# A change to a kernel

A Trainium2 kernel in Tile for eight cores. Each change is traced through the code before it is run; then its result is given, and at the end why.

## The inputs

From the reference program:

~~~python
D_MODEL = 1024
BATCH = 1
SEQ = 1024
DEPTH = 1
D_A = 2 * D_MODEL
CHUNK = 128
G_A = D_A // 128
N_HEADS_B = 8
HEAD_DIM_B = 128
D_B = N_HEADS_B * HEAD_DIM_B
PATTERNS = ((128, 1), (512, 4), (2048, 16))
N_SIDE = 64
BLK = 64
NEG = -1e30
EPS = 1e-6
SPLIT_WIDTHS = (D_A, D_A, D_A, D_B, D_B, D_B, D_B, D_MODEL, D_MODEL)
N_IN = sum(SPLIT_WIDTHS)
SPLIT_OFFS = tuple(int(o) for o in np.cumsum(SPLIT_WIDTHS)[:-1])
kernel_name = "hybrid_gmlp_dilated_attn_encoder"
_first_inputs = setup_float32
_narrow_inputs = setup_float32
_drawn_inputs = setup_float32
def setup_float32(seed: int = 0) -> dict:
    key = jax.random.key(0)
    ks = jax.random.split(key, 14)
    f32 = jnp.float32
    nrm = lambda k, shape, scale: jax.random.normal(k, shape, f32) * scale
    return {
        "x": jax.random.normal(ks[0], (BATCH, SEQ, D_MODEL), f32),
        "w_in": nrm(ks[1], (DEPTH, D_MODEL, N_IN), D_MODEL ** -0.5),
        "b_gate": nrm(ks[2], (DEPTH, 2 * D_MODEL), 0.02),
        "g_pre": 1.0 + nrm(ks[3], (DEPTH, D_MODEL), 0.02),
        "g_post": 1.0 + nrm(ks[4], (DEPTH, D_MODEL), 0.02),
        "sgu_ln_g": 1.0 + nrm(ks[5], (DEPTH, D_A), 0.02),
        "sgu_ln_b": nrm(ks[6], (DEPTH, D_A), 0.02),
        "w_spatial": nrm(ks[7], (DEPTH, G_A, CHUNK, CHUNK), CHUNK ** -0.5),
        "b_spatial": 1.0 + nrm(ks[8], (DEPTH, G_A, CHUNK), 0.1),
        "w_proj_a": nrm(ks[9], (DEPTH, D_A, D_MODEL), D_A ** -0.5),
        "w_proj_b": nrm(ks[10], (DEPTH, D_B, D_MODEL), D_B ** -0.5),
        "w_out": nrm(ks[11], (DEPTH, D_MODEL, D_MODEL), D_MODEL ** -0.5),
    }
def setup_float32(seed=0):
    import zlib
    import numpy as np
    out = dict(_first_inputs(seed))
    spreads = {}
    factors = {}
    for name, (base, spread) in spreads.items():
        noise = np.random.default_rng([zlib.crc32(name.encode()), seed]).standard_normal(out[name].shape)
        drawn = base * np.exp(spread * noise) if base else spread * noise
        out[name] = __import__('jax').numpy.asarray(drawn.astype(out[name].dtype))
    for name, factor in factors.items():
        out[name] = (out[name] * factor).astype(out[name].dtype)
    return out
def setup_float32(seed=0):
    out = dict(_narrow_inputs(seed))
    wider = {'b_gate': 11.25, 'g_post': 4.57, 'sgu_ln_g': 6.56, 'sgu_ln_b': 6.38}
    for name, times in wider.items():
        mean = out[name].mean()
        out[name] = (mean + times * (out[name] - mean)).astype(out[name].dtype)
    return out
def setup_float32(seed=0):
    import zlib
    import numpy as np
    out = dict(_drawn_inputs(seed))
    spreads = {}
    factors = {}
    for name, (base, spread) in spreads.items():
        noise = np.random.default_rng([zlib.crc32(name.encode()), seed]).standard_normal(out[name].shape)
        drawn = base * np.exp(spread * noise) if base else spread * noise
        out[name] = __import__('jax').numpy.asarray(drawn.astype(out[name].dtype))
    for name, factor in factors.items():
        out[name] = (out[name] * factor).astype(out[name].dtype)
    return out
def setup_inputs():
    return {k: jnp.asarray(v).astype(jnp.bfloat16) for k, v in setup_float32(0).items()}
~~~

## The kernel

This version passes the check below.

~~~python
import numpy as np
import concourse.bass as bass
from concourse import mybir
from concourse.kernels.custom_comms.operand import DstId, remote_transfer
from concourse.libnrt import (
    PhysicalAddress,
    get_dma_mask_from_physical,
    logical_to_physical_core_id,
)
from concourse.kernels.custom_comms.mesh import (
    tile_mesh_allgather_device,
    tile_mesh_alltoall_device,
)
BF = mybir.dt.bfloat16
F32 = mybir.dt.float32
AF = mybir.ActivationFunctionType
OP = mybir.AluOpType
GROUPS = [list(range(8))]
D, S, NH = 1024, 1024, 8
DA = 2048
EPS = 1e-6
NTB = 480
TW = 3 * 256 + NTB
ET = mybir.EngineType
def input_shard_spec():
    a8 = ("core_a", "core_b", "hbm")
    return {
        "x": (None, a8, None),
        "b_gate": (None, a8),
        "sgu_ln_g": (None, a8),
        "sgu_ln_b": (None, a8),
        "w_spatial": (None, a8, None, None),
        "b_spatial": (None, a8, None),
    }
def bias_tables():
    row = np.arange(128)
    tq = (4 * (row % 32) + row // 32)[:, None]
    w = np.arange(256)[None, :]
    d = np.abs(w - 64 - tq)
    n = np.abs(np.arange(NTB)[None, :] - 224 - (row % 32)[:, None])
    cnt = (n <= 64).astype(np.float64) + (n % 4 == 0)
    out = np.empty((NH, 128, TW), np.float32)
    for h in range(NH):
        slope = 2.0 ** (-8.0 * (h + 1) / NH)
        for v, ok in enumerate((w >= 64, w >= 0, w < 192)):
            out[h, :, 256 * v:256 * (v + 1)] = np.where((d <= 64) & ok, -slope * d, -1e30)
        out[h, :, 768:] = np.where(cnt > 0, -slope * 4 * n + np.log(np.maximum(cnt, 1)), -1e30)
    return out
def rank0_route(arm):
    rank = arm.logical % 8
    dst = logical_to_physical_core_id(arm.logical - rank, arm.node_id_4, trn_type="TRN2")
    pa = PhysicalAddress.from_phys(dst)
    return rank, pa.rid, pa.pnc, get_dma_mask_from_physical(arm.pa.phys, dst)
def kernel(tc, ins, outs):
    nc = tc.nc
    V, A, P, T, SP = nc.vector, nc.scalar, nc.gpsimd, nc.tensor, nc.sync
    x = ins["x"][0]
    w_in = ins["w_in"][0]
    out = outs[0][0]
    tabs = nc.inline_tensor(bias_tables(), name="attn_bias")
    pairs = nc.inline_tensor(np.tile(np.eye(32, dtype=np.float32) / D, (4, 4)), name="pairs")
    pid = nc.partition_id()
    with (
        tc.sbuf_pool(name="c", bufs=1) as c,
        tc.sbuf_pool(name="w2", bufs=2) as w2,
        tc.sbuf_pool(name="w3", bufs=3) as w3,
        tc.psum_pool(name="mm", bufs=4) as pm,
        tc.psum_pool(name="ps", bufs=4) as pss,
        tc.manual_schedule(engines={ET.PE, ET.Activation, ET.DVE, ET.SP}),
    ):
        xs = [c.tile([128, 512], BF, name=f"xs{i}") for i in range(2)]
        SP.dma_start(xs[0][:], x[:, 0:512])
        A.dma_start(xs[1][:], x[:, 512:1024])
        g8 = c.tile([8, 128], BF, name="g8")
        SP.dma_start(g8[:], ins["g_pre"][0].rearrange("(k p) -> k p", k=8))
        A.preload_act_table_set("natural_log_exp_and_others")
        wi = w_in.rearrange("(k p) n -> p k n", p=128)
        def wload(name, off, width, **kw):
            t = c.tile([128, 8, width], BF, name=name, **kw)
            SP.dma_start(t[:], wi[:, :, bass.ds(pid * width + off, width)])
            return t
        w_u = wload("w_u", 0, 256)
        wpa, wpbs, wos = [], [], []
        def late(lst, name, tag, shape, src, hook=False):
            t = c.tile(shape, BF, name=name, tag=tag)
            if hook:
                V.memset(t[:, 0, 0:1], 0.0)
            SP.dma_start(t[:], src)
            lst.append(t)
        def ld_pa(i):
            late(wpa, f"wpa{i}", f"wpa{i}", [128, 4, 1024],
                 ins["w_proj_a"][0].rearrange("(k p) n -> p k n", p=128)[:, 4 * i:4 * i + 4, :], i == 0)
        def ld_pb(i):
            late(wpbs, f"wpb{i}", f"wpb{i}", [128, 2, 1024],
                 ins["w_proj_b"][0].rearrange("(k p) n -> p k n", p=128)[:, 2 * i:2 * i + 2, :])
        def ld_o():
            t = c.tile([128, 8, 1024], BF, name="wo", tag="xTr")
            for i in range(2):
                ks = slice(4 * i, 4 * i + 4)
                SP.dma_start(t[:, ks], ins["w_out"][0].rearrange("(k p) n -> p k n", p=128)[:, ks, :])
                wos.append(t[:, ks])
        ones = c.tile([128, 128], F32, name="ones")
        V.memset(ones[:], 1.0)
        idb = c.tile([128, 128], BF, name="idb")
        P.affine_select(idb[:], ones[:], [[-1, 128]], OP.is_equal, 0.0, base=0, channel_multiplier=1)
        zero = c.tile([128, 512], BF, name="zero")
        V.memset(zero[:], 0.0)
        eps4 = c.tile([128, 1], F32, name="eps4")
        V.memset(eps4[:], 4 * EPS)
        pw = pm.tile([128, 512], F32, name="mm")
        def warm(n):
            for i in range(n):
                T.matmul(pw[:], zero[:, 0:128], zero[:], start=True, stop=True)
        warm(3)
        xt = c.tile([128, 8, 8, 8, 16], BF, name="xt", tag="xall")
        xTr = c.tile([128, 8, 1024], BF, name="xTr", tag="xTr")
        xTw = c.tile([128, 8, 1088], BF, name="xT")
        xT = xTw[:, :, 0:1024]
        vg = c.tile([128, 8, 256], BF, name="vg")
        vb = c.tile([128, 8, 128], BF, name="vb")
        st = c.tile([128, 8, 2], F32, name="st")
        ss = c.tile([128, 3], F32, name="ss")
        junk = c.tile([128, 1024], BF, name="junk", tag="ya")
        A.activation(junk[:, 0:512], xs[0][:], AF.Square, scale=D ** -0.5, accum_out=ss[:, 0:1])
        V.tensor_tensor_reduce(junk[:, 512:1024], xs[1][:], xs[1][:], 1.0 / D, EPS, OP.mult, OP.add, ss[:, 1:2])
        pt = pss.tile([128, 8, 128], BF, name="big")
        for k in range(4):
            T.transpose(pt[:, k, :], xs[0][:, 128 * k:128 * (k + 1)], idb[:])
        pg = pss.tile([128, 8], BF, name="big")
        T.transpose(pg[:], g8[:], idb[0:8, 0:8])
        gcol = c.tile([128, 8], BF, name="gcol")
        V.tensor_copy(gcol[:], pg[:])
        for k in range(4):
            T.transpose(pt[:, 4 + k, :], xs[1][:, 128 * k:128 * (k + 1)], idb[:])
        A.activation(ss[:, 2:3], ss[:, 0:1], AF.Ln, bias=ss[:, 1:2])
        A.activation(ss[:, 2:3], ss[:, 2:3], AF.Exp, scale=-0.5)
        xrs = []
        dgr = c.tile([128, 128], F32, name="dgr")
        for o, n in ((0, 1), (1, 1), (2, 2), (4, 4)):
            xr = c.tile([128, n, 8, 16], BF, name=f"xr{o}")
            V.tensor_tensor(
                xr[:].rearrange("p i k t -> p k i t"),
                pt[:, :, 16 * o:16 * (o + n)].rearrange("p k (i t) -> p k i t", t=16),
                gcol[:].unsqueeze(2).unsqueeze(3).broadcast_to([128, 8, n, 16]), OP.mult,
            )
            xrs += [xr[:, i] for i in range(n)]
            if o == 2:
                V.tensor_scalar(dgr[:], idb[:], ss[:, 2:3], None, OP.mult)
        warm(3)
        pr_ = pss.tile([128, 128], F32, name="big")
        T.matmul(pr_[:], ones[:], dgr[:], start=True, stop=True)
        rrow = c.tile([128, 128], F32, name="rrow")
        A.copy(rrow[:], pr_[:])
        A.preload_act_table_set("gelu_apprx_tanh_and_others")
        warm(1)
        rall = c.tile([128, 8, 128], F32, name="rall", tag="f4")
        rc = c.tile([128, 8, 1], F32, name="rc")
        sends = [(xt[:, i], xt[:, i].rearrange("p r k t -> p r (k t)"), xrs[i].rearrange("p k t -> p (k t)")) for i in range(8)]
        sends[6:6] = [(rall[:], rall[:], rrow[:])]
        sends[8:8] = [(rc[:], rc[:], ss[:, 2:3])]
        with tc.collective(replica_groups=GROUPS, shared_outs=[xt[:], rall[:], rc[:]], sems=len(sends)) as cc:
            incs = [
                cc.remote_dma_broadcast_einops(dst, src, remote_sem=cc.sems[i], repeat="R p f -> S p R f")
                for i, (_, dst, src) in enumerate(sends)
            ]
            for i, (got, _, _) in enumerate(sends):
                cc.wait_inc(cc.sems[i], incs[i], acquire=[got])
        def spread(i):
            V.tensor_copy(xTr[:].rearrange("p k (r i t) -> p i r k t", r=8, i=8)[:, i], xt[:, i])
        def scale(eng, b):
            ts = slice(128 * b, 128 * (b + 1))
            eng.tensor_tensor(xTw[:, :, ts], xTr[:, :, ts], rall[:, b, :].unsqueeze(1).broadcast_to([128, 8, 128]), OP.mult)
        for i in range(5):
            spread(i)
        w_va = c.tile([128, 8, 256], BF, name="w_va")
        V.memset(w_va[:, 0, 0:1], 0.0)
        for ks in (slice(0, 4), slice(4, 8)):
            SP.dma_start(w_va[:, ks, :], wi[:, ks, bass.ds(pid * 256 + DA, 256)])
        w_qk = c.tile([128, 2, 8, 128], BF, name="w_qk")
        w_vz = c.tile([128, 2, 8, 128], BF, name="w_vz")
        w_q, w_k, w_vb, w_zb = w_qk[:, 0], w_qk[:, 1], w_vz[:, 0], w_vz[:, 1]
        def hload(t, o):
            SP.dma_start(t, wi[:, :, bass.ds(pid * 128 + 3 * DA + 1024 * o, 128)])
        hload(w_k, 1)
        hload(w_q, 0)
        hload(w_vb, 2)
        bias = c.tile([128, TW], F32, name="bias")
        SP.dma_start(bias[:], tabs[bass.ds(pid, 1), :, :].rearrange("o p x -> (o p) x"))
        w_z = wload("w_z", 2 * DA, 256)
        hload(w_zb, 3)
        w_g = wload("w_g", 3 * DA + 4 * 1024, 256)
        ws = c.tile([128, 2, 128], BF, name="ws")
        SP.dma_start(ws[:], ins["w_spatial"][0].rearrange("g p q -> p g q"))
        bs = c.tile([128, 2, 128], BF, name="bs")
        SP.dma_start(bs[:], ins["b_spatial"][0:1, :, :].broadcast_to([128, 2, 128]))
        lng = c.tile([128, 256], BF, name="lng")
        SP.dma_start(lng[:], ins["sgu_ln_g"][0:1, :].broadcast_to([128, 256]))
        lnb = c.tile([128, 256], BF, name="lnb")
        SP.dma_start(lnb[:], ins["sgu_ln_b"][0:1, :].broadcast_to([128, 256]))
        bg = c.tile([128, 2], BF, name="bg")
        SP.dma_start(bg[:], ins["b_gate"][0].rearrange("(m p) -> p m", p=128), allow_slow_non_contiguous=True)
        gpost = c.tile([128, 256], BF, name="gpost")
        xown = c.tile([128, 4, 256], BF, name="xown")
        xo = x.rearrange("(c p) f -> p c f", c=4)
        for d in range(4):
            SP.dma_start(gpost[32 * d:32 * (d + 1), :], ins["g_post"][0:1, 256 * d:256 * (d + 1)].broadcast_to([32, 256]))
            SP.dma_start(xown[32 * d:32 * (d + 1), :, :], xo[:, :, 256 * d:256 * (d + 1)])
        pm2 = c.tile([128, 128], F32, name="pm2")
        SP.dma_start(pm2[:], pairs[:, :])
        uz = c.tile([128, 2, 1024], BF, name="uz")
        zb = c.tile([128, 1024], BF, name="zb")
        for h in range(2):
            pu = [pm.tile([128, 4, 128], F32, name="mm") for m in range(2)]
            for q in range(4):
                i = 4 * h + q
                for m in range(2):
                    for k in range(8):
                        T.matmul(pu[m][:, q, :], w_u[:, k, 128 * m:128 * (m + 1)], xt[:, i, :, k, :],
                                 start=(q + k == 0), stop=(k == 7), skip_group_check=True)
            for m in range(2):
                um = w2.tile([128, 4, 8, 16], F32, name="um", tag="sb")
                V.tensor_tensor(
                    um[:], pu[m][:].rearrange("p i (r t) -> p i r t", t=16),
                    rall[:].rearrange("p r (i t) -> p i r t", i=8)[:, 4 * h:4 * h + 4], OP.mult,
                )
                A.activation(
                    uz[:, m, :].rearrange("p (r i t) -> p i r t", r=8, i=8)[:, 4 * h:4 * h + 4], um[:], AF.Gelu_apprx_tanh,
                )
            if h == 0:
                for i in range(5, 8):
                    spread(i)
        for b in range(5):
            scale(V, b)
        for b in range(5, 8):
            scale(P, b)
        V.tensor_copy(xTw[:, :, 1024:1088], xTw[:, :, 0:64])
        for i in range(4):
            pv = pm.tile([128, 2, 256], F32, name="mm")
            for q, ks in ((0, 0), (1, 0), (0, 4), (1, 4)):
                b = 2 * i + q
                for k in range(ks, ks + 4):
                    T.matmul(pv[:, q, :], xTr[:, k, 128 * b:128 * (b + 1)], w_va[:, k, :],
                             start=(q + k == 0), stop=(k == 7), skip_group_check=True)
            for b in (2 * i, 2 * i + 1):
                A.activation(vg[:, b, :], pv[:, b % 2, :], AF.Gelu_apprx_tanh, scale=rc[:, b, :])
                s6 = w2.tile([128, 6], F32, name="s6")
                V.bn_stats(s6[:], vg[:, b, :])
                V.bn_aggr(st[:, b, :], s6[:])
        bgh = c.tile([128, 2], F32, name="bgh")
        P.tensor_scalar(bgh[:], bg[:], 0.5, None, OP.mult)
        m2 = c.tile([128, 8], F32, name="m2")
        V.tensor_tensor(m2[:], st[:, :, 0], st[:, :, 0], OP.mult)
        V.tensor_tensor(st[:, :, 1], st[:, :, 1], m2[:], OP.add)
        sta = c.tile([128, 8, 16], F32, name="sta")
        tile_mesh_allgather_device(
            tc, sta[:], st[:].rearrange("p b s -> p (b s)"), "R p f -> S p R f", replica_groups=GROUPS
        )
        for i in range(4):
            ld_pa(i)
        def proj(w, m, h):
            p = pm.tile([128, 512], F32, name="mm")
            for k in range(8):
                T.matmul(p[:], w[:, k, 128 * m:128 * (m + 1)], xT[:, k, 512 * h:512 * (h + 1)], start=(k == 0), stop=(k == 7))
            return p
        qT = c.tile([128, 8, 4, 32], BF, name="qT")
        kT = c.tile([128, 1152], BF, name="kT")
        kc = c.tile([128, 4, 256], BF, name="kc")
        V.memset(kT[:, 0:64], 0.0)
        V.memset(kT[:, 1088:1152], 0.0)
        for h in range(2):
            p = proj(w_k, 0, h)
            A.copy(kT[:, 64 + 512 * h:64 + 512 * (h + 1)], p[:])
            V.tensor_copy(kc[:, :, 128 * h:128 * (h + 1)], p[:].rearrange("e (n r) -> e r n", r=4))
        for h in range(2):
            p = proj(w_q, 0, h)
            A.mul(qT[:, 4 * h:4 * h + 4, :, :], p[:].rearrange("e (b n r) -> e b r n", b=4, r=4), 128 ** -0.5)
        wsT = c.tile([128, 2, 128], BF, name="wsT")
        for g in range(2):
            p = pss.tile([128, 128], BF, name="big")
            T.transpose(p[:], ws[:, g, :], idb[:])
            A.mul(wsT[:, g, :], p[:], 0.5)
        V.tensor_scalar(bs[:], bs[:], 0.5, None, OP.mult)
        sum2 = c.tile([128, 16], F32, name="sum2")
        V.tensor_reduce(sum2[:], sta[:].rearrange("p r f -> p f r"), axis=mybir.AxisListType.X, op=OP.add)
        V.tensor_scalar(sum2[:], sum2[:], 0.125, None, OP.mult)
        mv = sum2[:].rearrange("p (b s) -> p b s", s=2)
        var = c.tile([128, 8], F32, name="var")
        V.tensor_tensor(var[:], mv[:, :, 0], mv[:, :, 0], OP.mult)
        V.tensor_tensor(var[:], mv[:, :, 1], var[:], OP.subtract)
        V.tensor_scalar(var[:], var[:], 0.0, EPS, OP.max, OP.add)
        rstd = c.tile([128, 8], F32, name="rstd")
        A.preload_act_table_set("natural_log_exp_and_others")
        A.activation(rstd[:], var[:], AF.Ln)
        A.activation(rstd[:], rstd[:], AF.Exp, scale=-0.5)
        for b in range(8):
            P.tensor_scalar(vg[:, b, :], vg[:, b, :], mv[:, b, 0:1], rstd[:, b:b + 1], OP.subtract, OP.mult)
        P.tensor_tensor(vg[:], vg[:], lng[:].unsqueeze(1).broadcast_to([128, 8, 256]), OP.mult)
        P.tensor_tensor(vg[:], vg[:], lnb[:].unsqueeze(1).broadcast_to([128, 8, 256]), OP.add)
        A.preload_act_table_set("exp_and_others")
        PT = c.tile([128, 8, 4, 128], BF, name="PT", tag="xall")
        vbc = c.tile([128, 2, 4, 128], BF, name="vbc")
        vd = nc.dram_tensor("vd", [1024, 128], BF)
        mns, prs, ls, pss_ = {}, {}, {}, {}
        def scores(b0):
            bs4 = range(b0, b0 + 4)
            for b in bs4:
                pss_[b] = pss.tile([128, 512], F32, name="big")
                T.matmul(pss_[b][:, 0:256], qT[:, b, :, :].rearrange("e r n -> e (r n)"), kT[:, 128 * b:128 * b + 256],
                         start=True, stop=True, skip_group_check=True)
            for b in bs4:
                for r in range(4):
                    T.matmul(pss_[b][32 * r:32 * (r + 1), 256:512], qT[:, b, r, :], kc[:, r, :],
                             start=True, stop=True, skip_group_check=True, tile_position=(0, 32 * r))
        def smax(b):
            ps = pss_[b]
            sb = w2.tile([128, 512], F32, name="sb", tag="sb")
            mx = w2.tile([128, 2], F32, name="mx")
            v = 256 * (0 if b == 0 else 2 if b == 7 else 1)
            o = 768 + 224 - 32 * b
            V.tensor_tensor_reduce(sb[:, 0:256], ps[:, 0:256], bias[:, v:v + 256], -1.0, 3e38, OP.add, OP.min, mx[:, 0:1])
            V.tensor_tensor_reduce(sb[:, 256:512], ps[:, 256:512], bias[:, o:o + 256], -1.0, mx[:, 0:1], OP.add, OP.min, mx[:, 1:2])
            pr = prs[b] = w3.tile([128, 512], BF, name="pr")
            ls[b] = w3.tile([128, 1], F32, name="l")
            A.activation(pr[:], sb[:], AF.Exp, bias=mx[:, 1:2], scale=-1.0, accum_out=ls[b][:])
        dgs = {}
        def snorm(b):
            rl = w2.tile([128, 1], F32, name="rl")
            V.reciprocal(rl[:], ls[b][:])
            dgs[b] = w3.tile([128, 128], BF, name="dg")
            V.tensor_scalar(dgs[b][:], idb[:], rl[:], None, OP.mult)
        def ptrans(b):
            pt = pm.tile([128, 4, 128], F32, name="mm")
            for i in range(4):
                T.matmul(pt[:, i, :], prs[b][:, 128 * i:128 * (i + 1)], dgs[b][:], start=True, stop=True, skip_group_check=True)
            A.copy(PT[:, b, :, :], pt[:])
        def vb_half(h):
            p = pm.tile([128, 4, 128], F32, name="mm")
            for q in range(4):
                i = 4 * h + q
                for k in range(8):
                    kw = dict(start=(q + k == 0), stop=(k == 7), skip_group_check=True)
                    T.matmul(p[:, q, :], xTw[:, k, 64 + 128 * i:192 + 128 * i], w_vb[:, k, :], **kw)
            V.tensor_copy(vb[:, 4 * h:4 * h + 4, :], p[:])
        def z_step(m, h):
            hs = slice(512 * h, 512 * (h + 1))
            p = proj(w_z, m, h)
            th = w2.tile([128, 512], BF, name="th")
            A.activation(th[:], p[:], AF.Tanh, scale=0.5)
            def rest():
                zs = w2.tile([128, 512], BF, name="zs")
                V.scalar_tensor_tensor(zs[:], th[:], 1.0, p[:], OP.add, OP.mult)
                V.tensor_tensor(uz[:, m, hs], uz[:, m, hs], zs[:], OP.mult)
            return rest
        def zb_step(h):
            p = proj(w_zb, 0, h)
            th = w2.tile([128, 512], BF, name="th")
            A.activation(th[:], p[:], AF.Tanh, scale=0.5)
            return lambda: V.scalar_tensor_tensor(zb[:, 512 * h:512 * (h + 1)], th[:], 1.0, p[:], OP.add, OP.mult)
        gl = c.tile([128, 8, 2, 128], BF, name="gl")
        gate8 = c.tile([128, 8, 2, 128], BF, name="gate8")
        gate = gate8[:].rearrange("p r i t -> p (r i) t")
        def g_step(i):
            m, h = i // 2, i % 2
            p = proj(w_g, m, h)
            A.activation(gl[:, 4 * h:4 * h + 4, m, :], p[:].rearrange("p (b t) -> p b t", b=4), AF.Tanh,
                         bias=bgh[:, m:m + 1], scale=0.5)
        ya = c.tile([128, 8, 2, 128], BF, name="ya")
        yaT = c.tile([128, 8, 2, 128], BF, name="yaT")
        def sgu(g):
            if True:
                for h in range(2):
                    p = pss.tile([128, 4, 128], F32, name="big")
                    for q in range(4):
                        b = 4 * h + q
                        T.matmul(p[:, q, :], vg[:, b, 128 * g:128 * (g + 1)], wsT[:, g, :],
                                 start=(q == 0), stop=(q == 3), skip_group_check=True)
                    sg = w2.tile([128, 4, 128], BF, name="sg")
                    V.tensor_tensor(sg[:], p[:], bs[:, g, :].unsqueeze(1).broadcast_to([128, 4, 128]), OP.add)
                    V.tensor_tensor(
                        ya[:, 4 * h:4 * h + 4, g, :], sg[:],
                        uz[:, g, 512 * h:512 * (h + 1)].rearrange("p (b t) -> p b t", b=4), OP.mult,
                    )
            if g == 1:
              tile_mesh_alltoall_device(
                tc, yaT[:].rearrange("p r i t -> p r (i t)"), ya[:].rearrange("p r i t -> p r (i t)"), replica_groups=GROUPS
            )
        fill = [lambda: z_step(0, 0), lambda: z_step(0, 1), lambda: z_step(1, 0), lambda: z_step(1, 1),
                lambda: zb_step(0), lambda: zb_step(1), lambda: g_step(0), lambda: g_step(1)]
        vb_half(0)
        scores(0)
        smax(0)
        smax(1)
        snorm(0)
        vb_half(1)
        SP.dma_start(vd[64:960, :].rearrange("(i p) e -> p i e", p=128), vb[:, 0:7, :])
        SP.dma_start(vd[960:1024, :], vb[0:64, 7, :])
        SP.dma_start(vd[0:64, :], vb[64:128, 7, :])
        for i in range(2):
            SP.dma_start(vbc[:, i, :, :], vd[512 * i:512 * (i + 1), :].rearrange("(p r) e -> p r e", r=4))
        for i in range(4):
            ld_pb(i)
        rest = None
        for b in range(8):
            if b < 7:
                snorm(b + 1)
            if b < 6:
                smax(b + 2)
            if rest:
                rest()
            rest = fill[b]()
            ptrans(b)
            if b == 1:
                scores(4)
            if b == 7:
                ld_o()
            if b == 5:
                sgu(0)
            if b == 6:
                sgu(1)
        g_step(2)
        yb = c.tile([128, 1024], BF, name="yb")
        for h in range(2):
            p = pm.tile([128, 4, 4, 32], F32, name="mm")
            for q in range(4):
                b = 4 * h + q
                for i in range(2):
                    T.matmul(p[:, q, :, :].rearrange("e r n -> e (r n)"), vb[:, (b - 1 + i) % 8, :], PT[:, b, i, :],
                             start=(q + i == 0), stop=False, skip_group_check=True)
            for r in range(4):
                for i in range(2):
                    T.matmul(p[:, :, r, :], vbc[:, i, r, :], PT[:, 4 * h:4 * h + 4, 2 + i, 32 * r:32 * (r + 1)],
                             start=False, stop=(r + i == 4), skip_group_check=True)
            for q in range(4):
                b = 4 * h + q
                tok = lambda t: t[:, 128 * b:128 * (b + 1)].rearrange("e (n r) -> e r n", r=4)
                V.scalar_tensor_tensor(tok(yb), p[:, q, :, :], 0.5, tok(zb), OP.mult, OP.mult)
        ybT = c.tile([128, 8, 128], BF, name="ybT")
        tile_mesh_alltoall_device(
            tc, ybT[:], yb[:].rearrange("p (r t) -> p r t", r=8), replica_groups=GROUPS
        )
        mT = c.tile([128, 8, 128], BF, name="mT")
        ta = c.tile([128, 2, 8, 64], F32, name="ta", tag="f4")
        fin = c.tile([128, 4, 256], BF, name="fin")
        yg = c.tile([128, 4, 256], F32, name="yg", tag="uz")
        junk3 = c.tile([128, 256], BF, name="junk3", tag="ya")
        s2 = c.tile([128, 4], F32, name="s2")
        sq = c.tile([128, 4], F32, name="sq")
        po = {}
        def pa(ch, mid=None):
            ts = slice(64 * ch, 64 * (ch + 1))
            psA = pm.tile([128, 8, 64], F32, name="mm")
            for m in range(8):
                if m == 4 and mid:
                    mid()
                for k in range(16):
                    T.matmul(psA[:, m, :], wpa[k // 4][:, k % 4, 128 * m:128 * (m + 1)], yaT[:, k // 2, k % 2, ts],
                             start=(k == 0), stop=(k == 15))
            V.scalar_tensor_tensor(ta[:, ch, :, :], gate[:, 0:8, ts], 1.0, psA[:], OP.add, OP.mult)
        def pb(ch):
            ts = slice(64 * ch, 64 * (ch + 1))
            for h in range(2):
                psB = pss.tile([128, 4, 64], F32, name="big")
                q = slice(4 * h, 4 * h + 4)
                for m in range(4):
                    o = 128 * (4 * h + m)
                    for k in range(8):
                        T.matmul(psB[:, m, :], wpbs[k // 2][:, k % 2, o:o + 128], ybT[:, k, ts], start=(k == 0), stop=(k == 7))
                for t0, n in ((64 * ch, 64),) if ch == 0 or h == 0 else ((64, 32), (96, 32)):
                    tt = slice(t0, t0 + n)
                    pt_ = slice(t0 - 64 * ch, t0 - 64 * ch + n)
                    tb = w2.tile([128, 4, n], F32, name=f"tb{n}")
                    V.scalar_tensor_tensor(tb[:], gate[:, 8 + 4 * h:12 + 4 * h, tt], 1.0, psB[:, :, pt_], OP.add, OP.mult)
                    V.tensor_tensor(mT[:, q, tt], ta[:, ch, q, pt_], tb[:], OP.add)
        def wo_part(ch, k0, k1):
            if k0 == 0:
                po[ch] = pss.tile([128, 256], F32, name="big")
            for k in range(k0, k1):
                for q in range(4):
                    T.matmul(po[ch][32 * q:32 * (q + 1), :], mT[:, k, 32 * ch:32 * (ch + 1)],
                             wos[k // 4][:, k % 4, 256 * q:256 * (q + 1)], start=(k == 0), stop=(k == 7),
                             tile_position=(0, 32 * q), skip_group_check=True)
            if k1 == 8:
                A.activation(junk3[:], po[ch][:], AF.Square, accum_out=s2[:, ch:ch + 1])
                V.tensor_tensor(yg[:, ch, :], po[ch][:], gpost[:], OP.mult)
        pqs = {}
        def norm_pe(ch):
            pqs[ch] = pm.tile([128, 1], F32, name="mm")
            for q in range(4):
                T.matmul(pqs[ch][32 * q:32 * (q + 1), :], pm2[:, 32 * q:32 * (q + 1)], s2[:, ch:ch + 1],
                         start=True, stop=True, tile_position=(0, 32 * q), skip_group_check=True)
        def norm(ch):
            A.activation(sq[:, ch:ch + 1], pqs[ch][:], AF.Ln, bias=eps4[:])
            A.activation(sq[:, ch:ch + 1], sq[:, ch:ch + 1], AF.Exp, scale=-0.5)
            V.scalar_tensor_tensor(fin[:, ch, :], yg[:, ch, :], sq[:, ch:ch + 1], xown[:, ch, :], OP.mult, OP.add)
        g_step(3)
        tile_mesh_alltoall_device(
            tc, gate8[:].rearrange("p r i t -> p r (i t)"), gl[:].rearrange("p r i t -> p r (i t)"), replica_groups=GROUPS
        )
        pa(0)
        A.preload_act_table_set("natural_log_exp_and_others")
        pb(0)
        def wo_first():
            wo_part(0, 0, 8)
            wo_part(1, 0, 8)
        pa(1, wo_first)
        for ch in (0, 1):
            norm_pe(ch)
            norm(ch)
        pb(1)
        wo_part(2, 0, 4)
        wo_part(3, 0, 2)
        wo_part(2, 4, 8)
        wo_part(3, 2, 7)
        norm_pe(2)
        norm(2)
        wo_part(3, 7, 8)
        norm_pe(3)
        norm(3)
        allo = c.tile([128, 4, 2, 1024], BF, name="allo", tag="xall")
        with tc.collective(replica_groups=GROUPS, shared_outs=[allo[:]], sems=4) as cc:
            for arm in tc.SwitchCoreId([ET.Pool], n=256):
                rank, rid, pnc, mask = rank0_route(arm)
                if rank == 0:
                    cc.wait_entry_barrier(synchronizes=[allo[:]])
                    total = sum(
                        bin(get_dma_mask_from_physical(
                            logical_to_physical_core_id(arm.logical + r, arm.node_id_4, trn_type="TRN2"), arm.pa.phys
                        )).count("1")
                        for r in range(1, 8)
                    )
                    for ch in range(4):
                        cc.wait_inc(cc.sems[ch], total, acquire=[allo[:, ch]])
                else:
                    for ch in range(4):
                        engines = [e for e in range(16) if mask >> e & 1]
                        a, b = rank // 4, rank % 4
                        cc.remote_dma_fused([
                            remote_transfer(
                                dst_ids=[DstId(rid=rid, pnc=pnc)], dma_engine_mask=sum(1 << e for e in engines[q::4]),
                                remote_sem=cc.sems[ch].sem, src=fin[32 * q:32 * (q + 1), ch, :],
                                dst=allo[32 * b:32 * (b + 1), ch, a, 256 * q:256 * (q + 1)],
                            )
                            for q in range(4)
                        ])
        oview = out.rearrange("(a b c p) f -> c a b p f", a=2, b=4, c=4)
        fview = out[0:128, :].rearrange("(c p) (q f) -> c q p f", c=4, q=4)
        with tc.If(pid == 0):
            for c0 in (0, 2):
                for ch in (c0, c0 + 1):
                    SP.dma_start(fview[ch], fin[:, ch, :])
                for ch in (c0, c0 + 1):
                    SP.dma_start(oview[ch, 0, 1:], allo[32:, ch, 0, :])
                    SP.dma_start(oview[ch, 1], allo[:, ch, 1, :])
~~~

## The check

Each version is built for the chip and then run in the instruction-level simulator with its race detector on. The run must end, and the outputs must be finite and agree with the reference within bounds. A version can fail by a data race, a semaphore race, a deadlock, NaN or inf, wrong values, a read of memory that it has not written, or a refusal by the build. The simulator fills memory that was never written with NaN and refuses most reads of bytes that still belong to an earlier tile. Tile gives a tile its slot at its first write; tiles of one tag take their slots in the order in which the code first writes them, while other ready work may be reordered; a deadlock over slots is found when the kernel is built.

## Change 1, to the kernel above

~~~diff
--- before.py
+++ after.py
@@ -79,7 +79,10 @@
             t = c.tile([128, 8, width], BF, name=name, **kw)
             SP.dma_start(t[:], wi[:, :, bass.ds(pid * width + off, width)])
             return t
-        w_u = wload("w_u", 0, 256)
+        w_u = c.tile([128, 8, 256], BF, name="w_u")
+        def ld_u(eng, k0, k1):
+            eng.dma_start(w_u[:, k0:k1, :], wi[:, k0:k1, bass.ds(pid * 256, 256)])
+        ld_u(SP, 0, 5)
         wpa, wpbs, wos = [], [], []
         def late(lst, name, tag, shape, src, hook=False):
             t = c.tile(shape, BF, name=name, tag=tag)
@@ -134,6 +137,7 @@
             T.transpose(pt[:, 4 + k, :], xs[1][:, 128 * k:128 * (k + 1)], idb[:])
         A.activation(ss[:, 2:3], ss[:, 0:1], AF.Ln, bias=ss[:, 1:2])
         A.activation(ss[:, 2:3], ss[:, 2:3], AF.Exp, scale=-0.5)
+        ld_u(A, 5, 8)
         xrs = []
         dgr = c.tile([128, 128], F32, name="dgr")
         for o, n in ((0, 1), (1, 1), (2, 2), (4, 4)):
@@ -147,17 +151,19 @@
             if o == 2:
                 V.tensor_scalar(dgr[:], idb[:], ss[:, 2:3], None, OP.mult)
         warm(3)
+        T.matmul(pw[:, 0:256], zero[:, 0:128], zero[:, 0:256], start=True, stop=True)
         pr_ = pss.tile([128, 128], F32, name="big")
-        T.matmul(pr_[:], ones[:], dgr[:], start=True, stop=True)
+        pu = {(h, m): pm.tile([128, 4, 128], F32, name="mm") for h in range(2) for m in range(2)}
         rrow = c.tile([128, 128], F32, name="rrow")
-        A.copy(rrow[:], pr_[:])
-        A.preload_act_table_set("gelu_apprx_tanh_and_others")
-        warm(1)
         rall = c.tile([128, 8, 128], F32, name="rall", tag="f4")
         rc = c.tile([128, 8, 1], F32, name="rc")
         sends = [(xt[:, i], xt[:, i].rearrange("p r k t -> p r (k t)"), xrs[i].rearrange("p k t -> p (k t)")) for i in range(8)]
-        sends[6:6] = [(rall[:], rall[:], rrow[:])]
-        sends[8:8] = [(rc[:], rc[:], ss[:, 2:3])]
+        sends += [(rc[:], rc[:], ss[:, 2:3]), (rall[:], rall[:], rrow[:])]
+        def u_part(xi, i, m, ks):
+            h, q = divmod(i, 4)
+            for k in ks:
+                T.matmul(pu[h, m][:, q, :], w_u[:, k, 128 * m:128 * (m + 1)], xi[:, :, k, :],
+                         start=(q + k == 0), stop=(k == 7), skip_group_check=True)
         with tc.collective(replica_groups=GROUPS, shared_outs=[xt[:], rall[:], rc[:]], sems=len(sends)) as cc:
             incs = [
                 cc.remote_dma_broadcast_einops(dst, src, remote_sem=cc.sems[i], repeat="R p f -> S p R f")
@@ -174,7 +180,7 @@
             spread(i)
         w_va = c.tile([128, 8, 256], BF, name="w_va")
         V.memset(w_va[:, 0, 0:1], 0.0)
-        for ks in (slice(0, 4), slice(4, 8)):
+        for ks in (slice(0, 2), slice(2, 4), slice(4, 8)):
             SP.dma_start(w_va[:, ks, :], wi[:, ks, bass.ds(pid * 256 + DA, 256)])
         w_qk = c.tile([128, 2, 8, 128], BF, name="w_qk")
         w_vz = c.tile([128, 2, 8, 128], BF, name="w_vz")
@@ -207,42 +213,51 @@
             SP.dma_start(xown[32 * d:32 * (d + 1), :, :], xo[:, :, 256 * d:256 * (d + 1)])
         pm2 = c.tile([128, 128], F32, name="pm2")
         SP.dma_start(pm2[:], pairs[:, :])
+        for i in range(5, 8):
+            spread(i)
         uz = c.tile([128, 2, 1024], BF, name="uz")
         zb = c.tile([128, 1024], BF, name="zb")
+        for i in (0, 1):
+            for m in range(2):
+                u_part(xt[:, i], i, m, range(5))
+        T.matmul(pr_[:], ones[:], dgr[:], start=True, stop=True)
+        A.copy(rrow[:], pr_[:])
+        A.preload_act_table_set("gelu_apprx_tanh_and_others")
+        for i in (0, 1):
+            for m in range(2):
+                u_part(xt[:, i], i, m, range(5, 8))
+        for i in range(2, 8):
+            for m in range(2):
+                u_part(xt[:, i], i, m, range(8))
         for h in range(2):
-            pu = [pm.tile([128, 4, 128], F32, name="mm") for m in range(2)]
-            for q in range(4):
-                i = 4 * h + q
-                for m in range(2):
-                    for k in range(8):
-                        T.matmul(pu[m][:, q, :], w_u[:, k, 128 * m:128 * (m + 1)], xt[:, i, :, k, :],
-                                 start=(q + k == 0), stop=(k == 7), skip_group_check=True)
             for m in range(2):
                 um = w2.tile([128, 4, 8, 16], F32, name="um", tag="sb")
                 V.tensor_tensor(
-                    um[:], pu[m][:].rearrange("p i (r t) -> p i r t", t=16),
+                    um[:], pu[h, m][:].rearrange("p i (r t) -> p i r t", t=16),
                     rall[:].rearrange("p r (i t) -> p i r t", i=8)[:, 4 * h:4 * h + 4], OP.mult,
                 )
                 A.activation(
                     uz[:, m, :].rearrange("p (r i t) -> p i r t", r=8, i=8)[:, 4 * h:4 * h + 4], um[:], AF.Gelu_apprx_tanh,
                 )
-            if h == 0:
-                for i in range(5, 8):
-                    spread(i)
-        for b in range(5):
+        for b in range(4):
             scale(V, b)
-        for b in range(5, 8):
+        for b in range(4, 8):
             scale(P, b)
         V.tensor_copy(xTw[:, :, 1024:1088], xTw[:, :, 0:64])
+        pv = [pss.tile([128, 2, 256], F32, name="big") for i in range(4)]
+        def va_part(b, ks):
+            i, q = divmod(b, 2)
+            for k in ks:
+                T.matmul(pv[i][:, q, :], xTr[:, k, 128 * b:128 * (b + 1)], w_va[:, k, :],
+                         start=(q + k == 0), stop=(k == 7), skip_group_check=True)
+        for k in (0, 2):
+            for b in range(8):
+                va_part(b, (k, k + 1))
         for i in range(4):
-            pv = pm.tile([128, 2, 256], F32, name="mm")
-            for q, ks in ((0, 0), (1, 0), (0, 4), (1, 4)):
-                b = 2 * i + q
-                for k in range(ks, ks + 4):
-                    T.matmul(pv[:, q, :], xTr[:, k, 128 * b:128 * (b + 1)], w_va[:, k, :],
-                             start=(q + k == 0), stop=(k == 7), skip_group_check=True)
             for b in (2 * i, 2 * i + 1):
-                A.activation(vg[:, b, :], pv[:, b % 2, :], AF.Gelu_apprx_tanh, scale=rc[:, b, :])
+                va_part(b, range(4, 8))
+            for b in (2 * i, 2 * i + 1):
+                A.activation(vg[:, b, :], pv[i][:, b % 2, :], AF.Gelu_apprx_tanh, scale=rc[:, b, :])
                 s6 = w2.tile([128, 6], F32, name="s6")
                 V.bn_stats(s6[:], vg[:, b, :])
                 V.bn_aggr(st[:, b, :], s6[:])
~~~

### Trace

1. Hunks in order.
 - a: `w_u` becomes a plain tile filled by `ld_u(SP, 0, 5)`, k rows 0–4.
 - b: `ld_u(A, 5, 8)` fills k rows 5–7 from the scalar queue.
 - c: one extra matmul on `pw`. The `pr_` matmul, `A.copy(rrow[:], pr_[:])`, the table preload and `warm(1)` are removed here. Four `pu` tiles of tag "mm" are declared. `sends` is reordered so that `rc` is entry 8 and `rall` entry 9. `u_part` is defined.
 - d: the `w_va` load is split into k 0–1, 2–3 and 4–7.
 - e: `spread(5..7)` moves earlier, before the u matmuls. `u_part` runs for i = 0, 1 with k 0–4, then the `pr_` matmul, `A.copy(rrow...)` and the preload, then the remaining `u_part` calls.
 - f: `um` reads `pu[h, m]`. `scale` of block 4 moves from V to P.
 - g: `pv` becomes four tiles of tag "big", with k in the outer loop for k 0–3 and then k 4–7 per block.

2. Hunk a and b: are all bytes of `w_u` written before a read? The shape is [128, 8, 256]. `w_u[:, 0:5, :]` comes from SP and `w_u[:, 5:8, :]` from ACT. The ranges are disjoint and together cover 0–7. The source `bass.ds(pid * 256, 256)` equals the old `pid * width + off` with width 256 and off 0. Both calls are traced before the first `u_part`. The Trainium skill's DMA page makes a plain load from the SP or ACT queue legal HWDGE. Completion is guarded by the semaphores that Tile generates for the tile's readers, so two queues need no mutual order. Both writes are covered.

3. Hunk c, the extra `pw` matmul: `pw[:, 0:256]` with a 128x128 stationary operand and 256 moving columns fits one 2 KiB bank. Operands are `zero`, memset earlier. It is another warm-up and nothing reads `pw`.

4. Hunk c, slots of tag "mm" (4). First writes run `pw`, then `pu[0,0]` (i=0, m=0), `pu[0,1]` (i=0, m=1), `pu[1,0]` (i=4, m=0), `pu[1,1]` (i=4, m=1). The first three take free slots and `pu[1,1]` needs the slot of `pw`. The last access to `pw` is now the extra matmul, earlier on the same engine, so it can be released. No cycle arises there.

5. Hunk c, the sends list. Length 8 + 2 = 10 and `sems=len(sends)` gives ten semaphores. `incs[i]` and `cc.sems[i]` follow the same enumeration, so each wait still pairs with its own send. Entry 8 has source `ss[:, 2:3]`, written by the two ACT activations above the collective. Entries 0–7 have sources `xrs[i]`, written by V above the collective. Entry 9 has source `rrow[:]`.

6. Who writes `rrow` before entry 9 reads it? After the change the text order is: `rrow = c.tile(...)`, the `sends` list, `with tc.collective(...)` with its ten `remote_dma_broadcast_einops(dst, src, ...)` and ten `cc.wait_inc`, then five spreads, the weight loads, three spreads, `u_part` for i = 0, 1 with k 0–4, and only then `T.matmul(pr_[:], ones[:], dgr[:], ...)` and `A.copy(rrow[:], pr_[:])`. A search for another writer of `rrow` finds none: the old copy above the collective is removed by hunk c, and the tile has a name of its own with no earlier contents.

7. Could dependency tracking put the copy before the send? Dependencies come from access history in the order of the code. The send is a read traced first, and the later ACT copy is a write after that read. The recorded edge therefore makes the copy wait for the send, the reverse of what the value needs. The copy is also on ACT, an engine listed in `tc.manual_schedule`, so it keeps its traced place there.

8. Could the hardware order save it? The copy needs the `pr_` matmul, which follows, on PE, the matmuls `u_part(xt[:, 0], ...)` and `u_part(xt[:, 1], ...)`. Those read `xt`, acquired by waits 0 and 1 of the collective. So the send of entry 9 comes from code ahead of the whole chain and nothing makes it wait. At that read `rrow` has had no first write, so it has not even been given a slot by a write, and its 512 bytes per partition hold no data. This is a read of never-written memory on every core. With NaN fill it would spread through `rall` into `um` and every `xT` block.

9. Hunk d: `w_va` splits 0–2, 2–4, 4–8, covering all 8 k rows. The memset hook on `w_va[:, 0, 0:1]` is rewritten by the first DMA in traced order. No gap is left.

10. Hunk e, accumulation. For `pu[0, m]`, i=0 has q=0: k=0 starts and clears the bank's bits; i=1 has q=1 and never starts, so its first write to columns 128–255 finds clear bits and overwrites. Then k 5–7 accumulate on both. A middle trip, i=4: q=0, k=0 starts `pu[1, m]`, another bank. Last trip i=7: q=3, columns 384–511, overwrite then accumulate, stop at k=7. The Trainium skill's PSUM page describes this idiom of one first flag per bank with disjoint columns. The sums are right.

11. Hunk e, `spread(5..7)` writes `xTr` from `xt`, both acquired by then; the deleted copy inside `if h == 0` is replaced one for one.

12. Hunk f: `scale(P, 4)` reads `xTr` and `rall` and writes `xTw`, all SBUF, so GpSimd may take it. `um` reads `pu[h, m]` in PSUM and `rall` in SBUF, one PSUM input on V.

13. Hunk g, tag "big" (4): first writes `pt`, `pg`, `pr_`, then `pv[0..3]`. Readers of the first three (the `xr` products, `gcol`, `rrow`) precede on their engines, so slots free. Each `pv[i]` is 2·256·4 = 2048 bytes, one bank. `va_part(2i, (0,1))` starts the bank; block 2i+1 overwrites columns 256–511; trips k=2 and 4–7 accumulate; stop falls at k=7. This part is sound.

14. Weighing: the partial sums, slots and loads hold. The fault is certain on every schedule: the broadcast of `rrow` is traced ahead of its only write. It is met at the start of the collective, before NaN could reach an output or a comparison. The forecast is a refusal for a read of memory not yet written; a builder refusal of an unwritten tile is a less likely form of the same fault.

Verdict before the run: it reads memory that it has not written, or goes out of bounds (chance of passing: 4 in 100).

### Result

The version read memory that it had not written, or went out of bounds.

~~~text
concourse.bass_interp.WorkerFailure: Worker process crashed during simulation: 1 (exit code 1), 3 (exit code 1), 4 (exit code 1), 5 (exit code 1), 7 (exit code 1), 8 (exit code 1)
Worker 1 raised RuntimeError: Attempt to read data for sbuf tensor rrow_184 (id: 28) accessed memory that's uninitialized
(The other workers' errors are in this exception's `raised`, and on stderr.)
~~~

## Trying a fix

Step 6 found this fault: `rrow_184` in worker 1's error is its tile `rrow`, read by send entry 9. A repair has to supply the value before the collective; its inputs `ones` and `dgr` are ready there, whereas `u_part` needs `xt` from the collective.

~~~diff
--- before.py
+++ after.py
@@ -156,4 +156,6 @@
         pu = {(h, m): pm.tile([128, 4, 128], F32, name="mm") for h in range(2) for m in range(2)}
         rrow = c.tile([128, 128], F32, name="rrow")
+        T.matmul(pr_[:], ones[:], dgr[:], start=True, stop=True)
+        A.copy(rrow[:], pr_[:])
         rall = c.tile([128, 8, 128], F32, name="rall", tag="f4")
         rc = c.tile([128, 8, 1], F32, name="rc")
@@ -221,6 +223,4 @@
             for m in range(2):
                 u_part(xt[:, i], i, m, range(5))
-        T.matmul(pr_[:], ones[:], dgr[:], start=True, stop=True)
-        A.copy(rrow[:], pr_[:])
         A.preload_act_table_set("gelu_apprx_tanh_and_others")
         for i in (0, 1):
~~~

The matmul and the copy now precede the send of entry 9, so the send waits for the copy. The "big" order remains `pt`, `pg`, `pr_`, then `pv`, and no "mm" tile moves. The preload still precedes the first Gelu, and the copy runs under the earlier table set as before the change. The remaining risk is a fault hidden so far in the reordered sends, the five "mm" tiles on four slots or the four open `pv` banks; the recount finds none. Chance of passing: 86 in 100.

The patched version passed the check.

The pass confirms that the send of entry 9 now has a written source; the patched version was not run on a chip. No hunk was run alone, so none is proven by itself. The patch cures the fault. It gives up placing the `pr_` matmul and the copy behind the 20 matmuls of `u_part` with k 0–4. A second collective for entry 9 after the late copy would be another place to mend, untested; so "has to supply the value before the collective" above is too wide: what counts is that the write stands above the send of entry 9 in code order.

## Why change 1 failed

Here a send reads its source as the code has it at that point: Tile draws dependencies from accesses in code order, so a write traced later is ordered after the read and cannot feed it. The rule comes from Tile's described tracking. Before the change the copy stood above `sends`. By the code a chip would be harmed too: stale bytes would reach `rall` and scale `um` and `xTw`.

The trace in hindsight. The forecast was right, by the right cause. Step 6 decided it by listing the order of the sends and the only writer of `rrow`; steps 7 and 8 rightly excluded a rescue by tracking or by engine order. Step 11 is false in "both acquired by then": the `acquire=[got]` lists hold slices of `xt`, and `rall` and `rc`; `xTr` is a local tile in none of them. The conclusion that moving `spread(5..7)` is sound stands. The result settles step 14's doubt about a build refusal: the build went through and the simulator refused the read. Step 14 is also wrong in "at the start of the collective": the read belongs to the last of the ten sends. The patched version keeps the late `u_part` calls and the four `pv` tiles, and its pass supports steps 10 and 13 in the simulator only. The trace named no second fault, and none showed.

To carry over. When a change moves a computation past a collective, check that each send's source still has its write above the send in code order; for sends like those of this kernel, a write traced later is ordered after the read, not before it.
